# A change to a kernel

A Trainium2 kernel in Tile. Each change is traced through the code before it is run; then its result is given, and at the end why.

## The inputs

From the reference program:

~~~python
D_MODEL = 2048
BATCH = 1
SEQ = 256
DEPTH = 1
CHUNK = 64
D_BRANCH = D_MODEL // 2
HEAD_DIM = 64
RWKV_HEADS = D_BRANCH // HEAD_DIM
ATTN_HEADS = D_BRANCH // HEAD_DIM
LORA_DECAY = 64
LORA_ICLR = 64
DECAY_SCALE = 0.606531
PAST_CHUNKS = 8
PAST = PAST_CHUNKS * CHUNK
BAND = (PAST_CHUNKS + 1) * CHUNK
REL_CLIP = 256
N_BRANCH = 2
NORM_EPS = 1e-6
GN_EPS = 64e-5
IN_SIZES = (D_BRANCH,) * 8 + (D_MODEL,) * 2
D_IN = sum(IN_SIZES)
_first_inputs = first_inputs
_narrow_inputs = first_inputs
N_HEADS = 16
HEAD_DIM_2 = 128
N_KV_HEADS = 4
KV_REP = N_HEADS // N_KV_HEADS
D_ATTN = N_HEADS * HEAD_DIM_2
D_KV = N_KV_HEADS * HEAD_DIM_2
IDX_HEADS = 8
IDX_DIM = 64
TOPK_MAX = 256
Q_BLOCK = 128
SGU_CHUNK = 128
SGU_GROUPS = 16
D_SGU = D_MODEL
SGU_GROUP_DIM = D_SGU // SGU_GROUPS
D_FF = 4 * D_MODEL
REL_BUCKETS = 32
REL_MAX_DIST = 128
EPS = 1e-6
N_BRANCHES = 2
_first_inputs_2 = second_inputs
_narrow_inputs_2 = second_inputs
MIX_WIDTH = D_MODEL
POOL_WIDTH = MIX_WIDTH // 2
def setup_inputs(seed=0):
    out = dict(first_inputs(seed))
    for name, value in second_inputs(seed + 1).items():
        if name != "x":
            out[name + "_2"] = value
    for name, value in third_inputs(seed + 2).items():
        if name != "x":
            out[name + "_3"] = value
    return out
def setup_inputs(seed=0):
    import zlib
    import numpy as np
    out = dict(_drawn_inputs(seed))
    spreads = {}
    factors = {'rel_bias_2': 8.0,
     'norm1_g_2': 8.0,
     'sgu_ln_g_2': 8.0,
     'sgu_ln_b_2': 8.0,
     'sgu_b_2': 8.0,
     'norm2_g_2': 5.285}
    for name, (base, spread) in spreads.items():
        noise = np.random.default_rng([zlib.crc32(name.encode()), seed]).standard_normal(out[name].shape)
        drawn = base * np.exp(spread * noise) if base else spread * noise
        out[name] = __import__('jax').numpy.asarray(drawn.astype(out[name].dtype))
    for name, factor in factors.items():
        out[name] = (out[name] * factor).astype(out[name].dtype)
    return out
~~~

## The kernel

This version passes the check below. Parts that the changes do not touch are left out, as marked.

~~~python
import math
from contextlib import ExitStack
import numpy as np
import concourse.bass as bass
from concourse import mybir
F32 = mybir.dt.float32
F32R = mybir.dt.float32r
AF = mybir.ActivationFunctionType
ALU = mybir.AluOpType
AX = mybir.AxisListType
S, D = 256, 2048
EPS = 1e-6
NEG = -1e30
_VECS = [
    ("pre_norm_g", 16), ("post_norm_g", 16), ("mu_r", 8), ("mu_k", 8), ("mu_v", 8),
    ("mu_w", 16), ("mu_a", 16), ("w0", 8), ("a0", 8), ("k_k", 8), ("k_a", 8), ("r_k", 8),
    ("ln_x_g", 8), ("ln_x_b", 8), ("b_m0", 16), ("b_m1", 16),
    ("norm1_g_2", 16), ("sgu_ln_g_2", 16), ("sgu_ln_b_2", 16), ("norm2_g_2", 16), ("final_g_2", 16),
    ("norm_mix_g_3", 16), ("pool_scale_3", 8), ("pool_out_norm_g_3", 8),
# ... lines 20 to 43 left out
class Builder:
# ... lines 45 to 55 left out
        self.bgs, self.evq, self.after = [], [], {}
        self.st = {}
    def Q(self, name, shape=None, dt=F32):
        return self.quart.tile([128, 4, 256] if shape is None else shape, dt, name=name, tag="q")
    def X(self, name, shape, dt=F32):
        return self.tmp.tile(shape, dt, name=name, tag="x", bufs=5)
    def T(self, name="t", shape=None, dt=F32):
        return self.tmp.tile([128, 256] if shape is None else shape, dt, name=name, tag="t", bufs=12)
    def SM(self, shape, name="s"):
        return self.tmp.tile(shape, F32, name=name, tag="s", bufs=12)
    def PS(self, name="pbg"):
        return self.pb.tile([128, 512], F32, name=name, tag="bg")
    def newFM(self, name, n):
        return FM([self.Q(name) for _ in range(n // 4)])
    def newHL(self, name, n):
        return HL([self.Q(name, [128, 2, 512], F32R) for _ in range(n // 2)])
    def vec(self, name, i):
        c, _ = VCOL[name]
# ... lines 74 to 77 left out
    def constants(self):
# ... lines 79 to 82 left out
        self.ident = c.tile([128, 128], F32, name="ident")
        nc.gpsimd.memset(self.ident, 0.0)
        nc.gpsimd.affine_select(out=self.ident, in_=self.ident, pattern=[[-1, 128]],
# ... lines 86 to 88 left out
        nc.scalar.copy(c.tile([128, 1], F32, name="warm"), self.ones1)
        self.mhalf = c.tile([128, 32], F32, name="mhalf")
        nc.gpsimd.memset(self.mhalf, -0.5)
    def bg(self, gen):
        self.bgs.append([gen, 0])
# ... lines 94 to 127 left out
    def start(self, gen):
        if gen is not None and not next(gen, True):
            self.evq.append([gen, 0])
    def run(self, panels):
# ... lines 132 to 135 left out
        def load(upto):
            while loaded[0] < min(upto, 2 * n):
# ... lines 138 to 144 left out
                else:
                    src = p.w[p.c0 // p.ncols, (p.k0 + k) // p.half]
                    self.nc.sync.dma_start(t, src.rearrange("p (k c) -> p k c", c=p.ncols))
                self.after.pop(u, lambda: None)()
                loaded[0] += 1
        def cut(i, u):
# ... lines 151 to 153 left out
            hs, ls = split.setdefault(i, ([], []))
# ... lines 155 to 157 left out
            self.nc.scalar.copy(hi, t)
            self.nc.vector.tensor_tensor(lo, t, hi.bitcast(F32), op=ALU.subtract)
            hs.append(hi)
            ls.append(lo)
# ... lines 162 to 164 left out
        ps = {}
        nt = 1
        mm = self.nc.tensor.matmul
        for i, (p, g) in enumerate(groups):
# ... lines 169 to 171 left out
            hs, ls = split.pop(i)
            if g == 0:
                nt = (nt + 1) % 2 if p.mode == "T" else 1
                ps = {}
# ... lines 176 to 184 left out
            for j, tag in units:
                if g == 0:
                    ps[j] = self.pm.tile([128, 512], F32, name="pm", tag=tag)
                out = ps[j]
                for kk in range(p.kg):
                    hi, lo = hs[kk // p.half][:, kk % p.half, :], ls[kk // p.half][:, kk % p.half, :]
# ... lines 191 to 193 left out
                    if p.mode == "F":
                        c = slice(j * 128, (j + 1) * 128)
                        mm(out, hi[:, c], a, start=st, stop=False, skip_group_check=True)
                        mm(out[:, 256:512], lo[:, c], a[:, 0:256], start=False, stop=en, skip_group_check=True)
                    else:
# ... lines 199 to 201 left out
                        mm(o, ah, hi, start=st, stop=False, skip_group_check=True)
                        mm(o, ah, lo, start=False, stop=False, skip_group_check=True)
                        mm(o, al, hi, start=False, stop=en, skip_group_check=True)
# ... lines 205 to 213 left out
    def sum_halves(self, p):
        nc = self.nc
        a = self.T("ev")
        nc.scalar.copy(a, p[:, 256:512])
# ... lines 218 to 221 left out
    def split_act(self, dst, src):
        self.nc.scalar.copy(dst[:, 0:256], src)
        yield
        self.nc.vector.tensor_tensor(dst[:, 256:512], src, dst[:, 0:256].bitcast(F32), op=ALU.subtract)
    def scaled_split(self, dst, src, g):
        self.nc.scalar.activation(dst[:, 0:256], src, AF.Copy, scale=g)
        yield
        self.nc.vector.scalar_tensor_tensor(dst[:, 256:512], src, g, dst[:, 0:256].bitcast(F32),
                                            op0=ALU.mult, op1=ALU.subtract)
    def now(self, gen):
        for _ in gen:
            pass
    def sum_sq(self, accs):
        p = self.PS("pst")
# ... lines 236 to 240 left out
    def rstd(self, sums, n, eps=EPS):
        nc = self.nc
        ms = self.SM([128, 2], "ms")
        nc.vector.tensor_scalar(ms, sums, 1.0 / n, eps, op0=ALU.mult, op1=ALU.add)
        rt = self.const.tile([128, 2], F32, name="rt", tag="rt", bufs=6)
        nc.gpsimd.tensor_tensor(rt, ms, self.mhalf[:, 0:2], op=ALU.pow)
        return rt
    def bcast_psum(self, rt):
        p = self.PS("pbc")
        for t in range(2):
            self.nc.tensor.matmul(p[:, t * 128:(t + 1) * 128], rt[:, t:t + 1].to_broadcast([128, 128]),
                                  self.ident, start=True, stop=True)
        return p[:, 0:256]
    def bcast_tok(self, rt):
        rb = self.const.tile([128, 256], F32, name="rb", tag="rb", bufs=4)
        self.nc.scalar.copy(rb, self.bcast_psum(rt))
# ... lines 257 to 304 stand in the diff
        nc, c = self.nc, self.const
        m = self.mask1 = c.tile([128, 128], F32, name="mask1", tag="c128b")
        nc.gpsimd.memset(m, 1.0)
        for o in (0, 64):
            for cc, op in ((0, ALU.is_gt), (64, ALU.is_ge)):
                v = m[o:o + 64, cc:cc + 64]
                nc.gpsimd.affine_select(out=v, in_=v, pattern=[[1, 64]], compare_op=op, fill=0.0,
                                        base=0, channel_multiplier=-1)
        rm = self.rmask = c.tile([128, 256], F32, name="rmask", tag="c256a")
        nc.gpsimd.memset(rm, 1.0)
        nc.gpsimd.memset(rm[:, 0:256:64], 0.0)
        bo = self.bones = c.tile([128, 128], F32, name="bones", tag="c128a")
        nc.gpsimd.memset(bo, 0.0)
        nc.gpsimd.memset(bo[0:64, 0:64], 1.0)
        nc.gpsimd.memset(bo[64:128, 64:128], 1.0)
# ... lines 320 to 327 left out
    def input_norm(self, x, gname, hl, key):
# ... lines 329 to 334 left out
        acc = self.Q("acc")
        for q, t in enumerate(x.t):
# ... lines 337 to 339 left out
            else:
                sq = self.Q("sq")
# ... lines 342 to 344 left out
    def load_x(self, name, between=False):
        tiles = [self.Q(name) for _ in range(4)]
# ... lines 347 to 354 left out
    def block1(self):
# ... lines 356 to 359 left out
        self.bg(task)
# ... lines 361 to 371 left out
        self.bg(norm())
# ... lines 373 to 386 left out
        def to_tm(key):
            def f(j, p):
                r = self.need("r1")[0]
                if j == 0:
                    st[key] = self.Q(key, [128, 2, 512])
# ... lines 392 to 394 left out
        def bias(hh, s, p):
            g = hh // 4
            if g not in bt:
                t = bt[g] = self.Q("b1", [128, 4, 256])
                nc.sync.dma_start(t, a["bias1"][:, g * 4:(g + 1) * 4, :])
                nc.gpsimd.memset(t[0:64, :, 192:256], NEG)
            yield 2
            t = bt[g][:, hh % 4, :]
            nc.vector.tensor_tensor(s[:, 0:128], p[:, 0:128], t[:, 128:256], op=ALU.add)
            nc.vector.tensor_tensor(s[:, 128:384], p[:, 128:384], t, op=ALU.add)
        def att(hf):
            def rows(x):
                return lambda hh: st[x % hf][(hh // 2) % 4][(hh % 2) * 64:(hh % 2) * 64 + 64, :]
            def v(hh, t):
                return st["vt%d" % hf][:, t, (hh % 8) * 64:(hh % 8) * 64 + 64]
            def out(i, p):
                if i == 4 * hf:
                    st["ao%d" % hf] = self.newFM("ao", 4)
                nc.scalar.copy(st["ao%d" % hf][i % 4], p)
            yield from self.wait_tiles("q%d" % hf, "k%d" % hf)
            yield from self.attention(list(range(hf * 8, hf * 8 + 8)), rows("q%d"), rows("k%d"), v, bias, 64, out)
            st["att%d" % hf] = True
        def qkv(hf):
            c = 512 * hf
            for key, col, ri in (("q%d" % hf, 4096 + c, 2), ("k%d" % hf, 5120 + c, 1)):
                P.append(Panel(W, col, 512, 16, act, to_fm(key, 0, ri), pre=alloc(key, 4)))
            P.append(Panel(W, 6144 + c, 512, 16, act, to_tm("vt%d" % hf), mode="T",
                           post=(lambda hf=hf: self.bg(att(hf)))))
        def lora_load(t, k):
            nc.sync.dma_start(t[:, :, 0:128], a["w1a1"][0, k // 4].rearrange("p (k c) -> p k c", c=128))
            for name, c in (("mu_w", 0), ("mu_a", 64)):
                m = VCOL[name][0] + k
                nc.gpsimd.tensor_tensor(t[:, :, 128 + c:192 + c], t[:, :, c:c + 64],
                                        self.vecs[:, m:m + 4][:, :, None].to_broadcast([128, 4, 64]), op=ALU.mult)
            nc.gpsimd.tensor_tensor(t[:, :, 0:128], t[:, :, 0:128], t[:, :, 128:256], op=ALU.subtract)
        def lora_evac(j, p):
# ... lines 431 to 435 left out
            else:
# ... lines 437 to 440 left out
                w2 = st["w2"] = self.Q("w2", [128, 1024])
# ... lines 442 to 456 left out
        def rkv(hf):
            for n, c in (("r", 0), ("k", 1024), ("v", 2048)):
                key = "p%s%d" % (n, hf)
                P.append(Panel(W, c + 512 * hf, 512, 16, act, mixed(key, n, hf), pre=alloc(key, 4),
                               post=(lambda: self.bg(self.rwkv(hf))) if n == "v" else None))
        qkv(0)
        P.append(Panel(None, 0, 256, 16, act, lora_evac, load=lora_load))
        rkv(0)
        qkv(1)
        for hf in range(2):
            key = "za%d" % hf
            P.append(Panel(W, 7168 + 512 * hf, 512, 16, act, to_fm(key), pre=alloc(key, 4),
                           post=(lambda: self.bg(ya())) if hf else None))
        def ya():
# ... lines 471 to 479 left out
            for i in range(8):
                if i % 2 == 0:
                    st["yah"].t += self.newHL("yah", 2).t
                self.bg(ya_tile(i))
# ... lines 484 to 492 left out
        def ua_evac(q):
            def f(j, p):
# ... lines 495 to 497 left out
                nc.scalar.copy(a_, p[:, 256:512])
# ... lines 499 to 502 left out
        for q in range(4):
            P.append(Panel(a["w_branch_attn"], 512 * q, 512, 8, lambda kt: self.get("yah", kt), ua_evac(q),
                           pre=start_ua if not q else None))
        def ma_evac(q):
            def f(j, p):
# ... lines 508 to 510 left out
                nc.scalar.activation(s, s, AF.Sigmoid, bias=self.vec("b_m1", 4 * q + j))
# ... lines 512 to 515 left out
        for q in range(4):
            P.append(Panel(W, 10240 + 512 * q, 512, 16, act, ma_evac(q)))
        for hf in range(2):
# ... lines 519 to 524 left out
            P.append(Panel(W, 3072 + 512 * hf, 512, 16, act, to_fm(key), pre=alloc(key, 4),
                           post=lambda silu=silu: self.bg(silu())))
        def mr_evac(q):
            def f(j, p):
# ... lines 529 to 535 left out
                nc.scalar.activation(st["mr"][4 * q + j], s, AF.Sigmoid, bias=self.vec("b_m0", 4 * q + j))
# ... lines 537 to 552 left out
        for q in range(4):
            P.append(Panel(W, 8192 + 512 * q, 512, 16, act, mr_evac(q)))
        for q in range(4):
            P.append(Panel(a["w_branch_rwkv"], 512 * q, 512, 8, yr_act, ur_evac(q)))
# ... lines 557 to 560 left out
        def o_evac(q):
            def f(j, p):
# ... lines 563 to 566 left out
                nc.scalar.copy(a_, p[:, 256:512])
# ... lines 568 to 574 left out
        for q in range(4):
            P.append(Panel(a["w_out"], 512 * q, 512, 16, lambda kt: self.get("mg", kt), o_evac(q),
# ... lines 577 to 602 left out
    def rwkv(self, hf):
# ... lines 604 to 609 left out
        for i in range(0, 4, 2):
            pw, pa = self.PS("pw"), self.PS("pa")
            for u in range(2):
                f = slice((f0 + i + u) * 128, (f0 + i + u + 1) * 128)
                o = slice(u * 256, (u + 1) * 256)
                nc.tensor.matmul(pw[:, o], w2[0:64, f], lo[0:64, :], start=True, stop=True)
                nc.tensor.matmul(pa[:, o], w2[64:128, f], lo[64:128, :], start=True, stop=True)
            yield 2
            for u in range(2):
                o = slice(u * 256, (u + 1) * 256)
                nc.scalar.activation(sg[i + u], pw[:, o], AF.Sigmoid, bias=self.vec("w0", f0 + i + u))
                nc.scalar.activation(aa[i + u], pa[:, o], AF.Sigmoid, bias=self.vec("a0", f0 + i + u))
        yield from self.wait_tiles(*("p%s%d" % (n, hf) for n in "rkv"))
        r, k, v = (st["p%s%d" % (n, hf)] for n in "rkv")
        yield 2
        sq = []
        for i in range(4):
            sq.append(self.T("sq"))
            nc.scalar.activation(sq[i], k[i], AF.Square, scale=self.vec("k_k", f0 + i))
            yield
        yield 2
        pss = self.PS("pss")
        pv = pss[:, 0:16].rearrange("p (t h) -> p t h", t=2)
        for i in range(4):
            for t in range(2):
                nc.tensor.matmul(pv[:, t, 2 * i:2 * i + 2], sq[i][:, t * 128:(t + 1) * 128], self.hones,
                                 start=True, stop=True)
# ... lines 637 to 644 stand in the diff
        AR = [self.Q("AR", [128, 2, 4, 128]) for _ in range(2)]
        BK = [self.Q("BK", [128, 2, 4, 128]) for _ in range(2)]
        DC = self.tmp.tile([128, 4, 4], F32, name="DC", tag="DC", bufs=2)
        def operands(i):
            g = f0 + i
            a_, b_ = AR[i // 2][:, i % 2], BK[i // 2][:, i % 2]
            cs = self.T("cs")
            nc.vector.tensor_tensor_scan(cs, self.rmask, sg[i], 0.0, op0=ALU.mult, op1=ALU.add)
            ka = self.T("ka")
# ... lines 654 to 663 stand in the diff
            nc.scalar.activation(E[:, :, 1:65], c4(cs), AF.Exp, scale=-dec)
            nc.scalar.activation(cs, cs, AF.Exp, scale=dec)
            ku = self.T("ku")
            nc.vector.scalar_tensor_tensor(ku, k[i], self.vec("k_k", g), pk[:, 0:256], op0=ALU.mult, op1=ALU.mult)
            nc.vector.tensor_tensor(k[i], ka, k[i], op=ALU.mult)
            yield 2
            nc.gpsimd.tensor_tensor(ka, ku, aa[i], op=ALU.mult)
            nc.gpsimd.tensor_copy(DC[:, i, :], E[:, :, 64])
            nc.vector.scalar_tensor_tensor(a_[:, :, 0:64], c4(ku), -1.0, E[:, :, 0:64], op0=ALU.mult, op1=ALU.mult)
            nc.vector.tensor_tensor(a_[:, :, 64:128], c4(r[i]), E[:, :, 1:65], op=ALU.mult)
            yield
            nc.vector.scalar_tensor_tensor(ku, r[i], self.vec("r_k", g), k[i], op0=ALU.mult, op1=ALU.mult)
            for s, b0, k0 in ((slice(0, 64), 64, 0), (slice(64, 128), 0, 64)):
                nc.gpsimd.tensor_tensor(b_[s, :, b0:b0 + 64], c4(ka)[s], c4(cs)[s], op=ALU.mult)
                nc.gpsimd.tensor_tensor(b_[s, :, k0:k0 + 64], c4(k[i])[s], c4(cs)[s], op=ALU.mult)
            yield 3
            pk = self.PS("pbo")
            nc.tensor.matmul(pk[:, 0:256], self.bones, ku, start=True, stop=True)
            yield 2
            nc.vector.tensor_tensor(r[i], pk[:, 0:256], v[i], op=ALU.mult)
            st[("ops", hf, i)] = True
        for i in range(4):
            self.bg(operands(i))
# ... lines 687 to 690 left out
        ar = lambda i, c: AR[i // 2][:, i % 2, c, :]
        bk = lambda i, c: BK[i // 2][:, i % 2, c, :]
        LT = self.Q("LT", [128, 4, 4, 64])
        mU = self.mask1[:, 0:64][:, None, :].to_broadcast([128, 8, 64])
        for c in (0, 2):
            p = self.PS("pLT")
            for cc in range(2):
                for i in range(4):
                    o = slice((4 * cc + i) * 64, (4 * cc + i + 1) * 64)
                    A, B = ar(i, c + cc), bk(i, c + cc)
# ... lines 701 to 712 left out
        LD, X = self.Q("LD", [64, 1024]), self.Q("X", [64, 1024])
        nc.sync.dma_start(LD, d1)
        nc.gpsimd.memset(X, 0.0)
        nc.gpsimd.memset(X[:, 0:1024:33], 1.0)
        yield 8
        X3 = X.rearrange("p (t j) -> p t j", t=32)
        count = 0
        for s in range(31):
# ... lines 721 to 723 left out
            nc.vector.tensor_tensor(t3, LD[:, s * 32 + s + 1:s * 32 + 32][:, :, None].to_broadcast([64, n, m]),
                                    X3[:, s:s + 1, 0:m].to_broadcast([64, n, m]), op=ALU.mult)
# ... lines 726 to 733 left out
        nc.sync.dma_start(d2, X)
        Zt = self.Q("Zt", [64, 1024])
# ... lines 736 to 738 left out
        Z = self.Q("Z", [128, 4, 4, 64])
        nc.gpsimd.memset(Z, 0.0)
        X1 = self.X("X1", [128, 16, 32])
        Zf = Z.rearrange("p c i t -> p (c i) t")
# ... lines 743 to 750 left out
        T1 = self.X("T1", [128, 16, 32])
        p = self.PS("pT1")
# ... lines 753 to 755 left out
                                 X1[o:o + 32, u, :], start=True, stop=True)
        yield 2
        for o in (32, 96):
            nc.scalar.copy(T1[o:o + 32], p[o:o + 32, :].rearrange("p (u j) -> p u j", u=16))
        yield 3
        p = self.PS("pX21")
        for u in range(16):
            for o in (0, 64):
                nc.tensor.matmul(p[o:o + 32, u * 32:(u + 1) * 32], T1[o + 32:o + 64, u, :],
                                 Zf[o + 32:o + 64, u, 32:64], start=True, stop=True)
        yield 2
        for o in (0, 64):
            nc.vector.tensor_copy(Zf[o:o + 32, :, 32:64], p[o:o + 32, :].rearrange("p (u t) -> p u t", u=16))
        Pt, BT, UV = {}, {}, {}
# ... lines 770 to 831 stand in the diff
                    t = self.T("St", [128, 4, 64])
                    nc.vector.tensor_tensor(t, i4(pS), Sp, op=ALU.add)
# ... lines 834 to 849 stand in the diff
                yield from gram(c + 1)
        while not (all(("gn", hf, c) in st for c in range(4)) and "zs%d" % hf in st):
            yield
        yh = st["yr%d" % hf] = self.newHL("yrh", 4)
        def finish(i):
            t = self.T("yt")
            nc.scalar.activation(t, v[i], AF.Identity, scale=self.vec("ln_x_g", f0 + i), bias=self.vec("ln_x_b", f0 + i))
            yield 2
            nc.gpsimd.tensor_tensor(t, t, bv[i], op=ALU.add)
            nc.gpsimd.tensor_tensor(t, t, st["zr%d" % hf][i], op=ALU.mult)
            yield 2
            yield from self.split_act(yh[i], t)
            yh.ready.add(i)
        for i in range(4):
            self.bg(finish(i))
            yield
    def group_norm(self, y, out, key):
        nc = self.nc
        s = self.SM([128, 4], "gs")
        nc.vector.tensor_reduce(out=s, in_=y, axis=AX.X, op=ALU.add)
        nc.vector.tensor_scalar(s, s, 1.0 / 64, None, op0=ALU.mult)
        yc = self.T("yc", [128, 4, 64])
        nc.vector.tensor_tensor(yc, y, s[:, :, None].to_broadcast([128, 4, 64]), op=ALU.subtract)
        q = self.T("yq", [128, 4, 64])
        nc.scalar.activation(q, yc, AF.Square)
        yield 2
        s2 = self.SM([128, 4], "gs2")
        nc.vector.tensor_reduce(out=s2, in_=q, axis=AX.X, op=ALU.add)
        nc.vector.tensor_scalar(s2, s2, 1.0 / 64, 64e-5, op0=ALU.mult, op1=ALU.add)
        rs = self.SM([128, 4], "grs")
        nc.gpsimd.tensor_tensor(rs, s2, self.mhalf[:, 0:4], op=ALU.pow)
        yield 2
# ... lines 882 to 893 stand in the diff
        def f():
            yield 5
            sq = sums()
            yield 2
            rt = self.rstd(sq, n)
            yield 3
            rb = self.bcast_tok(rt)
            rq = None
            if scale is not None:
                rq = self.const.tile([128, 256], F32, name="rq", tag="rb", bufs=4)
                nc.scalar.mul(rq, rb, scale)
            if square:
                rq = self.const.tile([128, 256], F32, name="rq", tag="rb", bufs=4)
                nc.scalar.activation(rq, rb, AF.Square)
            self.st[key] = (rt, rb, rq)
        self.bg(f())
    def acc_sq(self, accs, x, i, n, scale=None, last=1):
        nc = self.nc
        kw = {} if scale is None else {"scale": scale}
        if i == 0:
            accs.append(self.newacc())
# ... lines 915 to 918 left out
        if i >= n - last:
            accs.append(s)
# ... lines 921 to 925 left out
    def add_to_x(self, x, p):
        nc = self.nc
        a = self.T("ev")
        nc.scalar.copy(a, p[:, 256:512])
# ... lines 930 to 933 left out
    def ff(self, w1, w2, h, rkey, done):
# ... lines 935 to 951 left out
        def down(d, q):
            def f(j, p):
# ... lines 954 to 960 left out
                if d == 3:
                    yield
                    yield from done(4 * q + j)
# ... lines 964 to 967 left out
        for d in range(4):
            for q in range(4):
                P.append(Panel(w1, 2048 * d + 512 * q, 512, 16, lambda kt: self.get(h, kt), up(d, q)))
            for q in range(4):
                P.append(Panel(w2, 512 * q, 512, 16, lambda kt, d=d: hact(d, kt), down(d, q), k0=16 * d))
# ... lines 973 to 981 left out
    def block2(self, start):
# ... lines 983 to 999 left out
        P.append(Panel(W, 3072, 512, 16, act, to_fm("qi"), pre=begin))
        def kw_evac(j, p):
            st["ix"] = self.Q("ix")
# ... lines 1003 to 1005 left out
            self.bg(self.topk())
        P.append(Panel(a["w_ix_2"], 0, 128, 16, act, kw_evac))
        for q in range(4):
            P.append(Panel(W, 512 * q, 512, 16, act, to_fm("q2", 4 * q, 2)))
        P.append(Panel(W, 2048, 512, 16, act, to_fm("k2")))
        def v_evac(j, p):
            if j == 0:
                st["vt2"] = self.Q("vt2", [128, 2, 512])
            nc.scalar.activation(st["vt2"][:, j, :], p, AF.Copy, scale=st["r2"][0][:, j:j + 1])
        bt = {}
        def bias(hh, s, p):
            g = hh // 4
            if g not in bt:
                bt[g] = self.Q("b2", [128, 4, 256])
                nc.sync.dma_start(bt[g], a["bias2"][:, g * 4:(g + 1) * 4, :])
            t = bt[g][:, hh % 4, :]
            nc.gpsimd.tensor_tensor(s[:, 0:128], t[:, 128:256], st["sel0"], op=ALU.add)
            nc.gpsimd.tensor_tensor(s[:, 128:384], t, st["sel1"], op=ALU.add)
            yield 3
            nc.vector.tensor_tensor(s, s, p[:, 0:384], op=ALU.add)
        def att():
            while "sel1" not in st:
                yield
            def out(hh, p):
                nc.scalar.copy(st["q2"][hh], p)
            yield from self.wait_tiles("q2", n=16)
            yield from self.wait_tiles("k2")
            yield from self.attention(list(range(16)), lambda hh: st["q2"][hh], lambda hh: st["k2"][hh // 4],
                                      lambda hh, t: st["vt2"][:, t, (hh // 4) * 128:(hh // 4 + 1) * 128],
                                      bias, 128, out)
            st["att2"] = True
        P.append(Panel(W, 2560, 512, 16, act, v_evac, mode="T", post=lambda: self.bg(att())))
        def vs_evac(q):
            def f(j, p):
# ... lines 1040 to 1042 left out
                if j == 0:
                    st["vs"].append(self.Q("vs", [128, 2, 512]))
                nc.scalar.activation(st["vs"][q][:, j, :], p, AF.Gelu_apprx_tanh, scale=st["r2"][0][:, j:j + 1],
                                     accum_out=st["vsum"][:, j, q:q + 1])
            return f
        for q in range(4):
            P.append(Panel(V, 2048 + 512 * q, 512, 16, act, vs_evac(q), mode="T",
                           post=(lambda: self.bg(self.mixing())) if q == 3 else None))
# ... lines 1051 to 1091 left out
        for q in range(4):
            P.append(Panel(V, 512 * q, 512, 16, act, us_evac(q)))
        for q in range(4):
            P.append(Panel(V, 6144 + 512 * q, 512, 16, act, gb_evac(q)))
        for q in range(4):
            P.append(Panel(V, 4096 + 512 * q, 512, 16, act, ga_evac(q)))
# ... lines 1098 to 1113 left out
        for q in range(4):
            P.append(Panel(a["w_out_2"], 512 * q, 512, 16, lambda kt: self.get("mg2", kt), o_evac(q)))
        return P
    def topk(self):
# ... lines 1118 to 1121 left out
        p = self.PS("pki")
        for o in (0, 64):
            nc.tensor.matmul(p[o:o + 64, 0:256], self.ident[0:64, 0:64], ix[0:64, 0, :], start=True, stop=True)
        pt = self.PS("pwi")
        for t in range(2):
            nc.tensor.transpose(pt[:, t * 128:(t + 1) * 128], ix[:, 0, t * 128:(t + 1) * 128], self.ident)
        yield
        nc.scalar.copy(ix[:, 1, :], p[:, 0:256])
        wt = self.SM([128, 2, 8], "wt")
        nc.scalar.mul(wt, pt[:, 0:256].rearrange("p (t c) -> p t c", t=2)[:, :, 64:72], (8 ** -0.5) * (64 ** -0.5))
        yield
        for t in range(2):
            nk = 128 * (t + 1)
            sc = ix[:, 2 + t, 0:nk]
            cm = self.cmask[:, 256 - nk:256]
            for hp in range(4):
                pp = []
                for u in range(2):
                    p = self.PS("pix")
                    o = slice(u * 64, u * 64 + 64)
                    nc.tensor.matmul(p[:, 0:nk], qi[hp][o, t * 128:(t + 1) * 128], ix[o, 1, 0:nk], start=True, stop=True)
                    pp.append(p)
                yield
                rl = [self.T("rl") for _ in range(2)]
# ... lines 1146 to 1148 left out
                for u in range(2):
                    hh = 2 * hp + u
                    nc.vector.scalar_tensor_tensor(sc, rl[u][:, 0:nk], wt[:, t, hh:hh + 1], sc if hh else cm,
                                                   op0=ALU.mult, op1=ALU.add)
        for t in range(2):
            nk = 128 * (t + 1)
            w = ix[:, 2 + t, 0:nk]
            for i in range(8):
                m8 = self.SM([128, 8], "m8")
# ... lines 1158 to 1169 left out
    def mixing(self):
# ... lines 1171 to 1173 left out
        mu = self.SM([128, 2], "mu")
        nc.vector.tensor_reduce(out=mu, in_=st["vsum"], axis=AX.X, op=ALU.add, negate=True)
        nc.vector.tensor_scalar(mu, mu, 1.0 / D, None, op0=ALU.mult)
        sq = self.SM([128, 2, 4], "vsq")
        for q in range(4):
            for t in range(2):
                s = self.X("vsq", [128, 512])
                nc.scalar.activation(s, vs[q][:, t, :], AF.Square, bias=mu[:, t:t + 1], accum_out=sq[:, t, q:q + 1])
            yield
        var = self.SM([128, 2], "var")
        nc.vector.tensor_reduce(out=var, in_=sq, axis=AX.X, op=ALU.add)
        rt = self.rstd(var, D)
        yield
        for q in range(4):
            ws = self.X("ws", [128, 4, 128])
            nc.sync.dma_start(ws, a["sguT"][:, 4 * q:4 * q + 4, :])
            nc.gpsimd.affine_select(out=ws, in_=ws, pattern=[[0, 4], [1, 128]], compare_op=ALU.is_ge, fill=0.0,
                                    base=0, channel_multiplier=-1)
            bs = self.X("bs", [128, 4, 128])
            src = a["sgu_b"][4 * q:4 * q + 4, :]
            nc.sync.dma_start(bs, bass.AP(tensor=src.tensor, offset=src.offset, ap=[[0, 128], [128, 4], [1, 128]]))
# ... lines 1195 to 1200 left out
            pr = self.PS("prs")
            nc.tensor.matmul(pr, self.ones, ws.rearrange("p g t -> p (g t)"), start=True, stop=True)
            rs = self.X("rsum", [128, 512])
            nc.scalar.copy(rs, pr)
            yield
            for g in range(4):
                fm = 4 * q + g
                p = self.PS("pmx")
                for t in range(2):
                    nc.tensor.matmul(p[:, t * 128:(t + 1) * 128], vs[q][:, t, g * 128:(g + 1) * 128], ws[:, g, :],
                                     start=True, stop=True)
                o = self.T("off")[:, 0:128]
                nc.vector.scalar_tensor_tensor(o, rs[:, g * 128:(g + 1) * 128], self.vec("sgu_ln_b_2", fm), bs[:, g, :],
                                               op0=ALU.mult, op1=ALU.add)
                yield
                nc.vector.scalar_tensor_tensor(mix[g].rearrange("p (c t) -> p c t", c=2),
                                               p[:, 0:256].rearrange("p (c t) -> p c t", c=2),
                                               self.vec("sgu_ln_g_2", fm), o[:, None, :].to_broadcast([128, 2, 128]),
                                               op0=ALU.mult, op1=ALU.add)
                st[("mix", fm)] = True
    def block2_ff(self):
        st, a = self.st, self.aps
        nc = self.nc
        def done(f):
# ... lines 1225 to 1236 left out
            if f == 15:
                self.bg(self.two_norms())
        return self.ff(a["w_ff1_2"], a["w_ff2_2"], "h2", "rf2", done)
    def two_norms(self):
# ... lines 1241 to 1246 left out
        s2 = self.SM([128, 2], "s2")
# ... lines 1248 to 1266 left out
    def block3(self):
# ... lines 1268 to 1280 left out
        def to_tm(key):
            def f(j, p):
                self.need("r3")
                if j == 0:
                    st[key] = self.Q(key, [128, 2, 512])
# ... lines 1286 to 1288 left out
        def bias(hh, s, p):
            g = hh // 4
            if g not in bt:
                bt[g] = self.Q("b3", [128, 4, 256])
                nc.sync.dma_start(bt[g], a["bias3"][:, g * 4:(g + 1) * 4, :])
            yield 2
            t = bt[g][:, hh % 4, :]
            nc.vector.tensor_tensor(s[:, 0:128], p[:, 0:128], t[:, 128:256], op=ALU.add)
            nc.vector.tensor_tensor(s[:, 128:384], p[:, 128:384], t, op=ALU.add)
        def att(hf):
            q, k, v = (st["%s3%d" % (n, hf)] for n in "qkv")
            def out(hh, p):
                if hh == 0:
                    st["ah"], st["acca"] = HL([]), []
                if hh % 2 == 0:
                    st["ah"].t += self.newHL("ah", 2).t
                self.start(finish(hh, p))
            def finish(hh, p):
                o = self.T("ao")
                nc.scalar.copy(o, p)
# ... lines 1309 to 1315 left out
            yield from self.attention(list(range(4 * hf, 4 * hf + 4)), lambda hh: q[hh % 4], lambda hh: k[hh % 4],
                                      lambda hh, t: v[:, t, (hh % 4) * 128:(hh % 4 + 1) * 128], bias, 128, out)
            st["att3%d" % hf] = True
        for hf in range(2):
            P.append(Panel(W, 512 * hf, 512, 16, act, to_fm("u3%d" % hf),
                           post=(lambda hf=hf: self.bg(self.pool(hf)))))
        for hf in range(2):
            c = 512 * hf
            P.append(Panel(W, 1024 + c, 512, 16, act, to_fm("q3%d" % hf, 2)))
            P.append(Panel(W, 2048 + c, 512, 16, act, to_fm("k3%d" % hf)))
            P.append(Panel(W, 3072 + c, 512, 16, act, to_tm("v3%d" % hf), mode="T",
                           post=(lambda hf=hf: self.bg(att(hf)))))
# ... lines 1328 to 1349 left out
        for part, fn in ((0, lambda kt: self.get("ph", kt)), (1, lambda kt: self.get("ah", kt))):
            for q in range(4):
                P.append(Panel(a["w_out_3"], 512 * q, 512, 8, fn, o_evac(part, q), k0=8 * part))
        return P
    def pool(self, hf):
# ... lines 1355 to 1358 left out
        pw = self.Q("pw", [128, 2, 2, 256])
        nc.sync.dma_start(pw, a["pool_w"][2 * hf:2 * hf + 2].rearrange("g (k p) f -> p g k f", p=128))
# ... lines 1361 to 1364 left out
        for gg in range(2):
# ... lines 1366 to 1369 left out
            while n < w:
                t = self.X("win", [128, 2, 256])
# ... lines 1372 to 1375 left out
            f = self.SM([128, 2, 16], "first")
            nc.vector.tensor_tensor(f, s[:, :, 0:16], st["inv"][:, g, :][:, None, :].to_broadcast([128, 2, 16]), op=ALU.mult)
            d = self.X("d", [128, 2, 256])
# ... lines 1379 to 1381 left out
            for ft in range(2):
                p = self.PS("ppl")
                for k in range(2):
                    nc.tensor.matmul(p[:, 0:256], pw[:, gg, k, ft * 128:(ft + 1) * 128], d[:, k, :],
# ... lines 1386 to 1401 left out
    def block3_ff(self):
        nc, st, a = self.nc, self.st, self.aps
        def done(f):
# ... lines 1405 to 1410 left out
        return self.ff(a["w_up_3"], a["w_down_3"], "h4", "r4", done)
# ... lines 1412 to 1414 left out
    def output(self):
# ... lines 1416 to 1421 left out
        for q, x in enumerate(st["x"].t):
            o = self.aps["out"][q].rearrange("p (k t) -> p k t", k=4)
            for k in (slice(0, 2), slice(2, 4)):
                nc.vector.tensor_tensor(x[:, k, :], x[:, k, :], rb[:, None, :].to_broadcast([128, 2, 256]), op=ALU.mult)
                (nc.sync if k.start else nc.scalar).dma_start(o[:, k, :], x[:, k, :])
def program(ctx, tc, aps):
# ... lines 1428 to 1430 left out
    b.run(b.block1() + b.block2(lambda h: b.bg(b.residual(h, "norm1_g_2", "r2"))) + b.block2_ff()
# ... lines 1432 to 1449 left out
def host_layout(i):
    c = np.ascontiguousarray
    o = {"xT": _tiles(i["x"][0].T, 256, 512)[0]}
    src = {
# ... lines 1454 to 1458 left out
    cols = [(src[n] if n in src else i[n][0]).reshape(w, 128).T for n, (_, w) in VCOL.items()]
    o["vecs"] = c(np.concatenate(cols, axis=1))
# ... lines 1461 to 1467 left out
    o["w1a1"] = _tiles(np.concatenate([i["w1"][0], i["a1"][0]], axis=1), 128, 512)
    o["w2a2"] = c(np.concatenate([i["w2"][0], i["a2"][0]], axis=0))
# ... lines 1470 to 1480 left out
def kernel(**inputs):
    import concourse.bacc as bacc
    import concourse.tile as tile
    from concourse.bass_utils import run_bass_kernel_spmd
# ... lines 1485 to 1493 left out
~~~

## The check

Each version is built for the chip and then run in the instruction-level simulator with its race detector on. The run must end, and the outputs must be finite and agree with the reference within bounds. A version can fail by a data race, a semaphore race, a deadlock, NaN or inf, wrong values, a read of memory that it has not written, or a refusal by the build. The simulator fills memory that was never written with NaN and refuses most reads of bytes that still belong to an earlier tile. Tile gives a tile its slot at its first write; tiles of one tag take their slots in the order in which the code first writes them, while other ready work may be reordered; a deadlock over slots is found when the kernel is built.

## Change 1, to the kernel above

~~~diff
--- before.py
+++ after.py
@@ -257,48 +257,56 @@
         return rb
     def attention(self, heads, q, k, v, bias, dim, out):
         nc = self.nc
-        pvs, done = {}, []
-        def head(h):
-            p = self.PS("psc")
-            qa, ka = q(h), k(h)
-            nc.tensor.matmul(p[:, 0:128], qa[:, 0:128], ka[:, 0:128], start=True, stop=True)
-            nc.tensor.matmul(p[:, 128:384], qa[:, 128:256], ka, start=True, stop=True)
-            s = self.X("sc", [128, 384])
-            yield from bias(h, s, p)
-            mx = self.SM([128, 2], "mx")
-            nc.vector.tensor_reduce(out=mx[:, 0:1], in_=s[:, 0:128], axis=AX.X, op=ALU.max, negate=True)
-            nc.vector.tensor_reduce(out=mx[:, 1:2], in_=s[:, 128:384], axis=AX.X, op=ALU.max, negate=True)
-            yield 2
-            sm = self.SM([128, 2], "sm")
-            nc.scalar.activation(s[:, 0:128], s[:, 0:128], AF.Exp, bias=mx[:, 0:1], accum_out=sm[:, 0:1])
-            nc.scalar.activation(s[:, 128:384], s[:, 128:384], AF.Exp, bias=mx[:, 1:2], accum_out=sm[:, 1:2])
-            yield 2
-            rs = self.SM([128, 2], "rs")
-            nc.vector.reciprocal(rs, sm)
-            nc.gpsimd.tensor_scalar(s[:, 0:128], s[:, 0:128], rs[:, 0:1], None, op0=ALU.mult)
-            nc.gpsimd.tensor_scalar(s[:, 128:384], s[:, 128:384], rs[:, 1:2], None, op0=ALU.mult)
+        done = []
+        def unit(hs):
+            ps = [self.PS("psc") for _ in hs]
+            for a in (0, 128):
+                for h, p in zip(hs, ps):
+                    qa, ka = q(h), k(h)
+                    nc.tensor.matmul(p[:, a:2 * a + 128], qa[:, a:a + 128], ka[:, 0:a + 128], start=True, stop=True)
+            ss = [self.X("sc", [128, 384]) for _ in hs]
+            for b in zip(*(bias(h, s, p) for h, s, p in zip(hs, ss, ps))):
+                yield max(n or 1 for n in b)
+            mxs = []
+            for s in ss:
+                mx = self.SM([128, 2], "mx")
+                mxs.append(mx)
+                nc.vector.tensor_reduce(out=mx[:, 0:1], in_=s[:, 0:128], axis=AX.X, op=ALU.max, negate=True)
+                nc.vector.tensor_reduce(out=mx[:, 1:2], in_=s[:, 128:384], axis=AX.X, op=ALU.max, negate=True)
+            yield 2
+            sms = []
+            for s, mx in zip(ss, mxs):
+                sm = self.SM([128, 2], "sm")
+                sms.append(sm)
+                nc.scalar.activation(s[:, 0:128], s[:, 0:128], AF.Exp, bias=mx[:, 0:1], accum_out=sm[:, 0:1])
+                nc.scalar.activation(s[:, 128:384], s[:, 128:384], AF.Exp, bias=mx[:, 1:2], accum_out=sm[:, 1:2])
+            yield 2
+            for s, sm in zip(ss, sms):
+                rs = self.SM([128, 2], "rs")
+                nc.vector.reciprocal(rs, sm)
+                nc.gpsimd.tensor_scalar(s[:, 0:128], s[:, 0:128], rs[:, 0:1], None, op0=ALU.mult)
+                nc.gpsimd.tensor_scalar(s[:, 128:384], s[:, 128:384], rs[:, 1:2], None, op0=ALU.mult)
             yield 3
-            p = self.PS("ptr")
-            nc.tensor.transpose(p[:, 0:128], s[:, 0:128], self.ident)
-            nc.tensor.transpose(p[:, 128:256], s[:, 128:256], self.ident)
-            nc.tensor.transpose(p[:, 256:384], s[:, 256:384], self.ident)
-            yield 2
-            nc.scalar.copy(s, p[:, 0:384])
-            yield 2
-            if dim == 128 or h % 2 == 0:
-                pvs[h * dim // 128] = self.PS("ppv")
-            pv = pvs[h * dim // 128]
-            o = pv[(h * dim) % 128:(h * dim) % 128 + dim, 0:256]
-            nc.tensor.matmul(o, v(h, 0), s[:, 0:256], start=True, stop=False, skip_group_check=True)
-            nc.tensor.matmul(o[:, 128:256], v(h, 1), s[:, 256:384], start=False, stop=True,
-                             skip_group_check=True)
-            if dim == 128 or h % 2:
+            for s in ss:
+                p = self.PS("ptr")
+                for c in range(0, 384, 128):
+                    nc.tensor.transpose(p[:, c:c + 128], s[:, c:c + 128], self.ident)
                 yield 2
-                out(h * dim // 128, pv[:, 0:256])
-            done.append(h)
-        for h in heads:
-            self.bg(head(h))
-            yield 3
+                nc.scalar.copy(s, p[:, 0:384])
+            yield 2
+            pv = self.PS("ppv")
+            os = [pv[(h * dim) % 128:(h * dim) % 128 + dim, 0:256] for h in hs]
+            for h, s, o in zip(hs, ss, os):
+                nc.tensor.matmul(o, v(h, 0), s[:, 0:256], start=True, stop=False, skip_group_check=True)
+            for h, s, o in zip(hs, ss, os):
+                nc.tensor.matmul(o[:, 128:256], v(h, 1), s[:, 256:384], start=False, stop=True, skip_group_check=True)
+            yield 2
+            out(hs[0] * dim // 128, pv[:, 0:256])
+            done.extend(hs)
+        n = 128 // dim
+        for i in range(0, len(heads), n):
+            self.bg(unit(heads[i:i + n]))
+            yield 3 * n
         while len(done) < len(heads):
             yield
     def block1_constants(self):
@@ -637,8 +645,11 @@
         yield 2
         mn = self.SM([128, 16], "mn")
         nc.vector.tensor_scalar(mn, pss[:, 0:16], 1e-24, None, op0=ALU.max)
-        rn = self.SM([128, 2, 8], "rn")
-        nc.gpsimd.tensor_tensor(rn.rearrange("p t h -> p (t h)"), mn, self.mhalf[:, 0:16], op=ALU.pow)
+        rn = self.SM([128, 16], "rn")
+        nc.gpsimd.tensor_tensor(rn, mn, self.mhalf[:, 0:16], op=ALU.pow)
+        yield
+        rx = self.Q("rx", [128, 2, 512])
+        nc.gpsimd.tensor_copy(rx.rearrange("p t (h n) -> p (t h) n", n=64), rn[:, :, None].to_broadcast([128, 16, 64]))
         yield 5
         while hf and "sub0" not in st:
             yield
@@ -654,10 +665,9 @@
             nc.scalar.activation(ka, aa[i], AF.Identity, scale=self.vec("k_a", g), bias=self.one_minus[:, 24 + g:25 + g])
             pk = self.PS("pkk")
             for t in range(2):
-                for u in range(2):
-                    nc.tensor.matmul(pk[u * 64:u * 64 + 64, t * 128:(t + 1) * 128],
-                                     rn[:, t, 2 * i + u:2 * i + u + 1].to_broadcast([128, 64]), self.ident,
-                                     start=True, stop=True)
+                nc.tensor.matmul(pk[:, t * 128:(t + 1) * 128],
+                                 rx[:, t, i * 128:(i + 1) * 128], self.ident,
+                                 start=True, stop=True)
             E = self.X("E", [128, 4, 65])
             nc.gpsimd.memset(E[:, :, 0:1], 1.0)
             yield 2
@@ -770,62 +780,82 @@
         def gram(c):
             P_ = Pt[c] = self.Q("P", [128, 2, 4, 128])
             m = self.mask1[:, None, :].to_broadcast([128, 4, 128])
+            ps = [self.PS("pgr") for _ in range(2)]
+            for i in range(4):
+                for par in range(2):
+                    o = slice(par * 64, par * 64 + 64)
+                    nc.tensor.matmul(ps[par][:, i * 128:(i + 1) * 128], bk(i, c)[o, :], ar(i, c)[o, :],
+                                     start=True, stop=True)
+            yield
             for par in range(2):
-                o = slice(par * 64, par * 64 + 64)
-                p = self.PS("pgr")
-                for i in range(4):
-                    nc.tensor.matmul(p[:, i * 128:(i + 1) * 128], bk(i, c)[o, :], ar(i, c)[o, :], start=True, stop=True)
-                yield
-                nc.vector.tensor_tensor(P_[:, par], p.rearrange("p (i t) -> p i t", i=4), m, op=ALU.mult)
+                nc.vector.tensor_tensor(P_[:, par], ps[par].rearrange("p (i t) -> p i t", i=4), m, op=ALU.mult)
             B_ = BT[c] = self.X("BT", [128, 4, 128])
             p = self.PS("pbt")
             for i in range(4):
                 nc.tensor.transpose(p[:, i * 128:(i + 1) * 128], bk(i, c), self.ident)
             yield
             nc.scalar.copy(B_, p.rearrange("p (i t) -> p i t", i=4))
-            U_ = UV[c] = self.X("UV", [128, 4, 2, 64])
-            p = self.PS("pvt")
-            for i in range(4):
-                for o in (0, 64):
-                    nc.tensor.matmul(p[o:o + 64, i * 64:(i + 1) * 64], v[i][o:o + 64, c * 64:(c + 1) * 64],
-                                     self.ident[o:o + 64, o:o + 64], start=True, stop=True)
-            yield
-            for par, o in ((0, 0), (1, 64)):
-                nc.scalar.copy(U_[o:o + 64, :, par, :], p[o:o + 64, 0:256].rearrange("p (i t) -> p i t", i=4))
+            if c % 2 == 0:
+                for u in (c, c + 1):
+                    UV[u] = self.X("UV", [128, 4, 2, 64])
+                p = self.PS("pvt")
+                for i in range(4):
+                    nc.tensor.transpose(p[:, i * 128:(i + 1) * 128], v[i][:, c * 64:(c + 2) * 64], self.ident)
+                yield
+                pv = p.rearrange("p (i h t) -> p i h t", i=4, h=2)
+                for u in range(2):
+                    for par in range(2):
+                        dst, src = UV[c + u][par * 64:par * 64 + 64, :, par, :], pv[u * 64:u * 64 + 64, :, par, :]
+                        if par:
+                            nc.vector.tensor_copy(dst, src)
+                        else:
+                            nc.scalar.copy(dst, src)
         yield from gram(0)
         Sp = None
         i4 = lambda p: p[:, 0:256].rearrange("p (i t) -> p i t", i=4)
         halves = ((0, slice(0, 64), slice(64, 128)), (1, slice(64, 128), slice(0, 64)))
         for c in range(4):
             P_, B_, U_ = Pt.pop(c), BT.pop(c), UV.pop(c)
-            pw = self.PS("pW")
+            pw, py = self.PS("pW"), self.PS("pY")
             for i in range(4):
                 o = slice(i * 64, (i + 1) * 64)
-                for par, f, w in halves:
-                    if c:
+                if c:
+                    for par, f, w in halves:
                         nc.tensor.matmul(pw[w, o], ar(i, c)[f, 0:64], Sp[f, i, :], start=True, stop=False,
                                          skip_group_check=True)
+                for par, f, w in halves:
                     nc.tensor.matmul(pw[w, o], P_[f, par, i, 0:64], U_[f, i, par, :], start=not c, stop=True,
                                      skip_group_check=True)
+            if c:
+                for i in range(4):
+                    for par, f, w in halves:
+                        nc.tensor.matmul(py[f, i * 64:(i + 1) * 64], ar(i, c)[f, 64:128], Sp[f, i, :], start=i == 0,
+                                         stop=False, skip_group_check=True)
             yield
             ws = self.T("ws", [128, 4, 64])
             nc.scalar.copy(ws, i4(pw))
             yield 2
-            pu = self.PS("pU")
+            pu = pw[:, 256:512]
             for i in range(4):
                 for par, f, w in halves:
-                    nc.tensor.matmul(pu[w, i * 64:(i + 1) * 64], Z[w, c, i, :], ws[w, i, :], start=True, stop=True)
+                    nc.tensor.matmul(pu[w, i * 64:(i + 1) * 64], Z[w, c, i, :], ws[w, i, :], start=True, stop=True,
+                                     skip_group_check=True)
             yield
             nc.scalar.copy(U_[64:128, :, 0, :], i4(pu)[64:128])
             nc.vector.tensor_copy(U_[0:64, :, 1, :], i4(pu)[0:64])
             yield 2
             Sn = None
+            pS = py[:, 256:512]
+            for i in range(4 if c < 3 else 0):
+                for par, f, w in halves:
+                    nc.tensor.matmul(pS[f, i * 64:(i + 1) * 64], B_[:, i, f], U_[:, i, par, :], start=not c and i == 0,
+                                     stop=True, skip_group_check=True)
+            for i in range(4):
+                for par, f, w in halves:
+                    nc.tensor.matmul(py[f, i * 64:(i + 1) * 64], P_[:, par, i, 64:128], U_[:, i, par, :], start=False,
+                                     stop=True, skip_group_check=True)
+            yield
             if c < 3:
-                pS = self.PS("pS")
-                for i in range(4):
-                    for par, f, w in halves:
-                        nc.tensor.matmul(pS[f, i * 64:(i + 1) * 64], B_[:, i, f], U_[:, i, par, :], start=True, stop=True)
-                yield
                 Sn = self.T("S", [128, 4, 64])
                 dc = DC[:, :, c][:, :, None].to_broadcast([128, 4, 64])
                 if c:
@@ -834,16 +864,6 @@
                     nc.vector.tensor_tensor(Sn, t, dc, op=ALU.mult)
                 else:
                     nc.vector.tensor_tensor(Sn, i4(pS), dc, op=ALU.mult)
-            py = self.PS("pY")
-            for i in range(4):
-                for par, f, w in halves:
-                    o = py[f, i * 64:(i + 1) * 64]
-                    nc.tensor.matmul(o, P_[:, par, i, 64:128], U_[:, i, par, :], start=True, stop=not c,
-                                     skip_group_check=True)
-                    if c:
-                        nc.tensor.matmul(o, ar(i, c)[f, 64:128], Sp[f, i, :], start=False, stop=True,
-                                         skip_group_check=True)
-            yield
             self.bg(self.group_norm(i4(py), v.t[0][:, :, c * 64:(c + 1) * 64], (hf, c)))
             Sp = Sn
             if c < 3:
@@ -882,12 +902,18 @@
         nc.vector.tensor_tensor(yc, yc, rs[:, :, None].to_broadcast([128, 4, 64]), op=ALU.mult)
         yield 3
         p = self.PS("pyt")
-        for i in range(4):
-            for o in (0, 64):
-                nc.tensor.matmul(p[o:o + 64, i * 64:(i + 1) * 64], yc[o:o + 64, i, :],
-                                 self.ident[o:o + 64, o:o + 64], start=True, stop=True)
+        for j in range(2):
+            nc.tensor.transpose(p[:, j * 128:(j + 1) * 128], yc[:, 2 * j:2 * j + 2, :].rearrange("p i t -> p (i t)"), self.ident)
         yield
-        nc.scalar.copy(out, p[:, 0:256].rearrange("p (i t) -> p i t", i=4))
+        o4 = out.rearrange("p (j e) t -> p j e t", e=2)
+        p4 = p[:, 0:256].rearrange("p (j h t) -> p j h t", j=2, h=2)
+        for e in range(2):
+            for par in range(2):
+                dst, src = o4[par * 64:par * 64 + 64, :, e, :], p4[e * 64:e * 64 + 64, :, par, :]
+                if par:
+                    nc.vector.tensor_copy(dst, src)
+                else:
+                    nc.scalar.copy(dst, src)
         self.st[("gn",) + key] = True
     def rstd_task(self, key, sums, n, scale=None, square=False):
         nc = self.nc
~~~

### Trace

1. The diff, hunk by hunk.
 - `attention`: `head(h)` becomes `unit(hs)`, with two heads when dim is 64 and one when dim is 128. It touches tags "bg", "x" and "s", and drives the `bias` generators through `zip`.
 - `rn` becomes [128,16]; a new "q" tile `rx` [128,2,512] feeds full-width matmuls into `pk`.
 - `gram`: two `pgr` banks open together; `pvt` serves two chunks, so `UV` gets two "x" tiles at even c.
 - Scan: `pu` moves to `pw[:, 256:512]` and `pS` to `py[:, 256:512]`, with new start flags.
 - `group_norm`: eight small matmuls become two transposes, and one copy becomes four.

2. Score matmuls in `unit`. For a=0 the slice `p[:, a:2 * a + 128]` is 0:128 with keys 0:128. For a=128 it is 128:384 with keys `ka[:, 0:256]`. Both match the removed lines. Heads h and h+1 write different `psc` tiles, so the row tiles 0:64 and 64:128 do not meet in a bank. This place closes.

3. The bias line: `for b in zip(*(bias(h, s, p) for h, s, p in zip(hs, ss, ps))): yield max(n or 1 for n in b)`. Are both bias generators run to their ends? The block1 `bias` loads `bt[g]` if needed, does `yield 2`, and only then issues `nc.vector.tensor_tensor(s[:, 0:128], ...)` and `nc.vector.tensor_tensor(s[:, 128:384], ...)`. Take hf=0, hs=[0,1].
 - Round 1: `zip` calls next on generator 0, which loads the bias tile and yields 2. It then calls next on generator 1, where `g` is 0 and already in `bt`, and that yields 2. `b` is (2,2) and the unit yields 2.
 - Round 2: `zip` calls next on generator 0. It issues both additions for head 0, then ends with StopIteration. Python's `zip` stops at the first exhausted iterator and does not call the later ones. Generator 1 stays suspended at its `yield 2`; its two additions are never issued.

4. Does anything else write `ss[1]` before its first read? After the loop comes `for s in ss: ... nc.vector.tensor_reduce(out=mx[:, 0:1], in_=s[:, 0:128], ...)`. The tile came from `self.X("sc", [128, 384])`, which only allocates. The first write to it is the in-place Exp activation, which is later and itself reads `s`. No DMA or memset touches it. The reduce for head 1 therefore reads a tile with no written byte.

5. How often does this occur? `heads` has 8 entries in each block1 half and `n = 128 // dim` is 2, so the units are [0,1], [2,3], [4,5], [6,7], then [8,9] to [14,15]. In each the second head loses its bias additions: heads 1, 3, up to 15. In blocks 2 and 3 dim is 128, n is 1, and `zip` over one generator runs it to its end, so those blocks are unaffected. The loss is decided while Python emits the instructions, so it holds on every schedule.

6. The tail of `unit`. `pv` takes both heads at partitions 0:64 and 64:128. The start flags of the two heads clear different quadrants of the bank, as the Trainium skill's PSUM page describes for `first_mm`. Both starts come first, then the accumulations onto columns 128:256, whose bits are set. `out(hs[0] * dim // 128, ...)` gives index 0 for [0,1] and 4 for [8,9], which agrees with `i == 4 * hf`.

7. `rx`: column (t, h*64+n) holds `rn[:, t*8+h]`. The matmul with `rx[:, t, i*128:(i+1)*128]` and the identity puts head 2i on partitions 0:63 and head 2i+1 on 64:127, the same values as the removed pairs. `rn` is written before the copy, and GpSimd touches only SBUF here.

8. `pvt`: the transpose of `v[i][:, c*64:(c+2)*64]` puts tokens of chunk c+u on partitions u*64 and features par*64+t in columns. The copy goes to `UV[c+u][par*64:...]`, the layout the removed matmuls gave. At c=0 this makes UV[0] and UV[1]; at c=2, UV[2] and UV[3]; pops at 0 to 3 find all four. Every quarter that the later U copies leave out is written.

9. Scan flags. For c>0, i=0 of `py` starts in 0:64 and in 64:128, clearing both halves of the bank, columns 256:512 included. Later i without start overwrite on clear bits; `pS` then overwrites; the last `P_` matmuls add to set bits. For c=0, `pS` with i=0 starts, the rest overwrite, and `py` finds clear bits and overwrites. For c=3, `pS` is skipped. In `pw` the two starts of one i fall on different quadrants, so neither clears the other before its add; `pu` starts only after `ws` has been copied. These flags are consistent.

10. `group_norm`: the transpose of `yc[:, 2j:2j+2, :]` gives partitions e*64+feature and columns par*64+token. `o4[par*64.., :, e, :]` from `p4[e*64.., :, par, :]` restores head i=2j+e in half par. The indices agree.

11. Slots of tag "x", with 5 buffers: a two-head unit holds two "sc" tiles, and `UV[1]` now lives from gram(0) to the end of c=1. Pressure is higher while att(1) overlaps rwkv(0). The "bg" count and the driver of `bgs` are in omitted lines, so a cycle cannot be shown. This remains a lesser possibility.

12. Weighing. The unwritten score tile of head 1 is certain and comes in the first attention unit of block1, ahead of the scan. Its effect should appear as a read of never-written memory at the `tensor_reduce`; NaN downstream or a build complaint about a tile read before its first write are the neighbouring forms. The slot pressure of step 11 ranks below it. The forecast is a failure by an unwritten read.

Verdict before the run: it reads memory that it has not written, or goes out of bounds (chance of passing: 3 in 100).

### Result

The version read memory that it had not written, or went out of bounds.

~~~text
RuntimeError: Attempt to read data for sbuf tensor sc_823 (id: 143) accessed memory that's uninitialized
~~~

## Trying a fix

Steps 3 and 4 found this fault: `sc_823` is likely the `ss[1]` of the first two-head unit, read uninitialized at its `tensor_reduce`. The repair must run every `bias` generator to its own end. The other printed `zip` calls pair equal-length lists.

~~~diff
--- before.py
+++ after.py
@@ -266,6 +266,9 @@
                     nc.tensor.matmul(p[:, a:2 * a + 128], qa[:, a:a + 128], ka[:, 0:a + 128], start=True, stop=True)
             ss = [self.X("sc", [128, 384]) for _ in hs]
-            for b in zip(*(bias(h, s, p) for h, s, p in zip(hs, ss, ps))):
-                yield max(n or 1 for n in b)
+            gens = [bias(h, s, p) for h, s, p in zip(hs, ss, ps)]
+            b = [next(g, 0) for g in gens]
+            while any(w != 0 for w in b):
+                yield max(w or 1 for w in b)
+                b = [next(g, 0) for g in gens]
             mxs = []
             for s in ss:
~~~

Each round now advances every generator before its end is judged, so both heads' additions are issued before the first `tensor_reduce`. A bare yield gives None, which differs from the sentinel 0. The waits stay 2 or 3. What remains is slot pressure: two "sc" tiles per unit, two `UV` tiles in tag "x", and open "bg" banks whose count is not printed. The scan's flags trace cleanly, so passing is the likelier outcome. Chance of passing: 83 in 100.

The patched version passed the check.

The pass confirms that draining both generators removes the unwritten read, and that neither slot pressure nor the new scan flags fail this check. It does not test the other hunks alone, and the patched version was not run on a chip. The patch cures the fault: it issues the missing additions, adds no ordering beyond what they need, and gives up neither the two-head units nor any overlap. No other printed place needed mending to pass this check.

## Why change 1 failed

The rule that decides the case is Python's: `zip` ends at the first exhausted iterator and does not resume the later ones, so where the generators yield equally often, work placed after the last `yield` is lost in all but the first. The removed `yield from bias(h, s, p)` protected the two additions of the block1 `bias`, since it ran each head's generator to its end.

A chip would be harmed too (not run): the missing additions are absent from the program, so odd heads of block1 would apply softmax to leftover SBUF bytes, and their scores in PSUM would never be used.

The trace in hindsight. The forecast was right, and by the right cause. Step 3 decided it, and step 4 holds: the first write to that tile is the in-place Exp, after the reduce has read it. The count in step 5 also holds, though the run stopped at its first such read. Step 11 rested on left-out lines and called slot pressure on tag "x" only possible. The patched version keeps the same tiles and buffer count and passed, so no slot deadlock arises in its build. The flags and layouts in steps 6 to 10 stand unchanged in the patched version.

To carry over. When a change drives several generators together with `zip` in place of `yield from`, check what each issues after its last `yield`: all but the first of equal-length generators lose that tail, a longer generator loses all that follows the last `yield` it reached, and any tile that only the lost part writes stays unwritten.
